# A change to a kernel

A Trainium2 kernel in Tile. Each change is traced through the code before it is run; then its result is given, and at the end why.

## The inputs

From the reference program:

~~~python
D_MODEL = 1024
BATCH = 1
SEQ = 1024
DEPTH = 2
MIX_WIDTH = D_MODEL
ATT_WIDTH = MIX_WIDTH // 2
FOURIER_WIDTH = MIX_WIDTH - ATT_WIDTH
N_HEADS = 8
HEAD_DIM = ATT_WIDTH // (2 * N_HEADS)
V_HEAD_DIM = 2 * HEAD_DIM
N_FGROUPS = 4
FGROUP_DIM = FOURIER_WIDTH // N_FGROUPS
IN_COLS = 3 * ATT_WIDTH + FOURIER_WIDTH
D_FF = ((8 * D_MODEL + 3 * 256 - 1) // (3 * 256)) * 256
Q_BLOCK = 128
LN_EPS = 1e-5
SUBLN_EPS = 1e-5
ALPHA = (2.0 * DEPTH) ** 0.25
BETA = (8.0 * DEPTH) ** -0.25
LAMBDA_STD = 0.1
kernel_name = 'hymba_diffattn_fnet_deepnorm_encoder'
_drawn_inputs = setup_inputs
def setup_inputs(seed: int = 0) -> dict:
    key = jax.random.key(seed)
    ks = jax.random.split(key, 16)
    f32 = jnp.float32
    nrm = lambda k, shape: jax.random.normal(k, shape, f32)
    return {
        'x': nrm(ks[0], (BATCH, SEQ, D_MODEL)),
        'ln_in_g': 1.0 + 0.01 * nrm(ks[1], (D_MODEL,)),
        'ln_in_b': 0.01 * nrm(ks[2], (D_MODEL,)),
        'w_in': nrm(ks[3], (DEPTH, D_MODEL, IN_COLS)) * D_MODEL ** -0.5,
        'lam_params': LAMBDA_STD * nrm(ks[4], (DEPTH, 4, HEAD_DIM)),
        'subln_g': 1.0 + 0.01 * nrm(ks[5], (DEPTH, V_HEAD_DIM)),
        'w_f': nrm(ks[6], (DEPTH, N_FGROUPS, FGROUP_DIM, FGROUP_DIM)) * FGROUP_DIM ** -0.5,
        'b_f': 0.01 * nrm(ks[7], (DEPTH, FOURIER_WIDTH)),
        'w_o': nrm(ks[8], (DEPTH, MIX_WIDTH, D_MODEL)) * (MIX_WIDTH ** -0.5 * BETA),
        'ln1_g': 1.0 + 0.01 * nrm(ks[9], (DEPTH, D_MODEL)),
        'ln1_b': 0.01 * nrm(ks[10], (DEPTH, D_MODEL)),
        'w_gu': nrm(ks[11], (DEPTH, D_MODEL, 2 * D_FF)) * D_MODEL ** -0.5,
        'w_down': nrm(ks[12], (DEPTH, D_FF, D_MODEL)) * (D_FF ** -0.5 * BETA),
        'ln2_g': 1.0 + 0.01 * nrm(ks[13], (DEPTH, D_MODEL)),
        'ln2_b': 0.01 * nrm(ks[14], (DEPTH, D_MODEL)),
    }
def setup_inputs(seed=0):
    import zlib
    import numpy as np
    out = dict(_drawn_inputs(seed))
    spreads = {}
    factors = {'ln_in_g': 4.741,
     'ln_in_b': 2.824,
     'lam_params': 4.736,
     'subln_g': 35.763,
     'b_f': 33.919,
     'ln1_g': 3.685,
     'ln1_b': 3.479,
     'ln2_g': 3.815,
     'ln2_b': 3.603}
    for name, (base, spread) in spreads.items():
        noise = np.random.default_rng([zlib.crc32(name.encode()), seed]).standard_normal(out[name].shape)
        drawn = base * np.exp(spread * noise) if base else spread * noise
        out[name] = __import__('jax').numpy.asarray(drawn.astype(out[name].dtype))
    for name, factor in factors.items():
        out[name] = (out[name] * factor).astype(out[name].dtype)
    return out
~~~

## The kernel

This version passes the check below. Parts that the changes do not touch are left out, as marked.

~~~python
import itertools
import math
from contextlib import ExitStack, nullcontext
import numpy as np
import concourse.bass as bass
import concourse.tile as tile
from concourse import mybir
from concourse.masks import make_identity
from concourse._compat import with_exitstack
F32 = mybir.dt.float32
F16 = mybir.dt.float16
F32R = mybir.dt.float32r
AF = mybir.ActivationFunctionType
ALU = mybir.AluOpType
AX = mybir.AxisListType
P = 128
S = 1024
D = 1024
DEPTH = 2
NT = S // P
ND = D // P
ATT = 512
NH = 8
HD = 32
VD = 64
NG = 4
DFF = 2816
NF = DFF // P
QW = 2
TILES = [4, 5, 6, 7, 0, 1, 2, 3]
HOLD = 5
PRE = 4, 3
OFF = [(5, 4), (5, 4), (5, 4), (4, 3)]
GROUPS = [1] + [2] * 9 + [3]
FIRST, LAST = GROUPS[0], NF - GROUPS[-1]
UNITS1 = [0, 0, 1, 2, 1, 2, 2, 0, 2, 2, 2, 2, 0, 0]
UNITS = [2] * 14
LAG = 3
LASTU = [2] * 14 + [0] * 7
EA, EB = False, True
PLAN = {("3", 0): ["L2"], ("3", 1): ["R2"],
# ... lines 42 to 47 left out
AHEAD = {("3", i) for i in range(4)}
LOOK = 4
ALPHA = (2.0 * DEPTH) ** 0.25
EPS = 1e-5
LAM_INIT = [0.8 - 0.6 * math.exp(-0.3 * l) for l in range(DEPTH)]
BIG = 3.0e38
def f32(t):
    return t.bitcast(F32)
@with_exitstack
def encoder(ctx: ExitStack, tc: tile.TileContext, x, ln_in_g, ln_in_b, w_in, lam_params, subln_g,
            w_f, b_f, w_o, ln1_g, ln1_b, w_gu, w_down, ln2_g, ln2_b, dist_c, dft_c, grp_c, qsc_c, out):
    nc = tc.nc
    sb = ctx.enter_context(tc.tile_pool(name="sb", bufs=1))
    ps = ctx.enter_context(tc.tile_pool(name="ps", bufs=1, space=bass.MemoryType.PSUM))
    dr = ctx.enter_context(tc.tile_pool(name="dr", bufs=1, space=bass.MemoryType.DRAM))
    BUFS = {"v": 8, "stk": 4, "stq": 4, "aT": 6, "E": 6, "raw": 4, "w": 2, "st": 2, "su": 2, "on": 3, "dist": 1, "ot": 1}
    cnt = [0]
    def nm(s):
        cnt[0] += 1
        return f"{s}_{cnt[0]}"
    swap = [0]
    def blk(tag, shape=(P, 1024), dt=F32):
        if tag == "s":
            swap[0] ^= 1
            tag = ("su", "st")[swap[0]]
        return sb.tile(list(shape), dt, tag=tag, name=nm(tag), bufs=BUFS[tag])
    def small(shape, tag, bufs, dt=F32):
        return sb.tile(list(shape), dt, tag=tag, name=nm(tag), bufs=bufs)
    alt = [0]
    def bank(tag=None):
        if tag is None:
            alt[0] ^= 1
            tag = ("mm", "tr")[alt[0]]
        return ps.tile([P, 512], F32, tag=tag, name=nm(tag), bufs=2)
    def dbank():
        return ps.tile([P, 1024], F32, tag="S", name=nm("S"), bufs=2)
    def load(o, i):
        nc.sync.dma_start(out=o, in_=i)
    ident = sb.tile([P, P], F32, tag="ident", name="ident")
    make_identity(nc, ident)
    zero = sb.tile([P, 2], F32, tag="zero", name="zero")
    nc.gpsimd.memset(zero, 0.0)
    for shape, tag in (([P, 2, 6], "bst"), ([P, 4], "bmv")):
        nc.gpsimd.memset(small(shape, tag, 4), 0.0)
    mhalf = sb.tile([P, 1], F32, tag="mhalf", name="mhalf")
    nc.gpsimd.memset(mhalf, -0.5)
    qsc = sb.tile([P, NH // 2], F32, tag="qsc", name="qsc")
    load(qsc, qsc_c)
    bfT = sb.tile([P, DEPTH, NG], F32, tag="bfT", name="bfT")
    subg = sb.tile([P, DEPTH], F32, tag="subg", name="subg")
    nlam = sb.tile([P, DEPTH], F32, tag="nlam", name="nlam")
    lams = sb.tile([P, DEPTH, 2], F32, tag="lams", name="lams")
    hTh = sb.tile([P, ND, S], F32R, tag="hTh", name="hTh")
    hTl = sb.tile([P, ND, S], F32R, tag="hTl", name="hTl")
    h_dram = dr.tile([NT, P, D], F32, tag="h_dram", name="h_dram")
    u_dram = dr.tile([NG, P, S], F32, tag="u_dram", name="u_dram")
    a_dram = dr.tile([NH, P, ATT], F32, tag="a_dram", name="a_dram")
    def split(hi, lo, src, hi_eng, lo_eng):
        if hi_eng is nc.scalar:
            nc.scalar.copy(hi, src)
        else:
            hi_eng.tensor_copy(out=hi, in_=src)
        lo_eng.tensor_tensor(out=lo, in0=src, in1=f32(hi), op=ALU.subtract)
    def mm3(o, ah, al, bh, bl, start, stop, more=False):
        nc.tensor.matmul(o, ah, bh, start=start, stop=False, skip_group_check=more)
        nc.tensor.matmul(o, ah, bl, start=False, stop=False, skip_group_check=more)
        return nc.tensor.matmul(o, al, bh, start=False, stop=stop, skip_group_check=more)
    def load_params():
        lamp = blk("raw", (P, DEPTH, 4 * HD))
        lamm = blk("raw", (P, DEPTH, 2, HD))
        for l in range(DEPTH):
            load(bfT[:, l, :], b_f[l].rearrange("(g p) -> p g", p=P))
            for half in range(2):
                load(subg[half * VD:(half + 1) * VD, l:l + 1], subln_g[l].rearrange("(d o) -> d o", o=1))
            load(lamp[:, l, :], lam_params[l].rearrange("a d -> (a d)").partition_broadcast(P))
        lv = lamp.rearrange("p l (a b d) -> p l a b d", a=2, b=2)
        for l in range(DEPTH):
            nc.vector.tensor_tensor(out=lamm[:, l], in0=lv[:, l, :, 0, :], in1=lv[:, l, :, 1, :], op=ALU.mult)
            nc.vector.tensor_reduce(out=lams[:, l, :], in_=lamm[:, l], op=ALU.add, axis=AX.X)
            nc.scalar.activation(lams[:, l, :], lams[:, l, :], AF.Exp)
            nc.vector.tensor_tensor(out=nlam[:, l:l + 1], in0=lams[:, l, 1:2], in1=lams[:, l, 0:1], op=ALU.subtract)
            nc.vector.tensor_scalar_add(nlam[:, l:l + 1], nlam[:, l:l + 1], -LAM_INIT[l])
            nc.vector.tensor_scalar_mul(subg[:, l:l + 1], subg[:, l:l + 1], math.sqrt(VD) * (1.0 - LAM_INIT[l]))
    def load_dist(act=False):
        dist = blk("dist", (P, 2048), F16)
        for c in range(4):
            t = blk("raw", (P, 480))
            load(t, dist_c[:, c * 480:(c + 1) * 480])
            if act:
                nc.scalar.copy(dist[:, c * 480:(c + 1) * 480], t)
            else:
                nc.vector.tensor_copy(out=dist[:, c * 480:(c + 1) * 480], in_=t)
        return dist
    def load_ln(g, b):
        t = [blk("E"), blk("E")]
        load(t[0], g.partition_broadcast(P))
        load(t[1], b.partition_broadcast(P))
        return t
    def layer_norm(r, gb, eng=None, store=None):
        st = small([P, 2, 6], "bst", 4)
        for k in range(2):
            nc.vector.bn_stats(out=st[:, k, :], in_=r[:, k * 512:(k + 1) * 512])
        mv = small([P, 4], "bmv", 4)
        nc.vector.bn_aggr(out=mv[:, 0:2], in_=st)
        rs, nmr = mv[:, 2:3], mv[:, 3:4]
        nc.vector.tensor_scalar_add(rs, mv[:, 1:2], EPS)
        nc.gpsimd.tensor_tensor(out=rs, in0=rs, in1=mhalf, op=ALU.pow)
        nc.vector.tensor_scalar(out=nmr, in0=mv[:, 0:1], scalar1=rs, scalar2=-1.0, op0=ALU.mult, op1=ALU.mult)
        for c in [slice(0, D)] if store is None else [slice(0, D // 2), slice(D // 2, D)]:
            nc.scalar.activation(r[:, c], r[:, c], AF.Identity, bias=nmr, scale=rs)
            nc.vector.tensor_tensor(out=r[:, c], in0=r[:, c], in1=gb[0][:, c], op=ALU.mult)
            (eng or nc.gpsimd).tensor_tensor(out=r[:, c], in0=r[:, c], in1=gb[1][:, c], op=ALU.add)
            if store is not None:
                load(store[:, c], r[:, c])
    def transpose_in(r, i):
        for half in range(2):
            pt = bank("tr").rearrange("p (a b) -> p a b", a=4)
            for j in range(4):
                c = (half * 4 + j) * P
                nc.tensor.transpose(pt[:, j, :], r[:, c:c + P], ident)
            hi = hTh[:, half * 4:half * 4 + 4, i * P:(i + 1) * P]
            lo = hTl[:, half * 4:half * 4 + 4, i * P:(i + 1) * P]
            split(hi, lo, pt, nc.scalar, nc.vector)
    VH = 256
    def load_v(l):
        ts = []
        for k in range(4):
            t = blk("E", (P, 2, 2, VH), F32R)
            raw = blk("raw", (P, 2, VH))
            load(raw, w_in[l, k * 256:(k + 1) * 256, 2 * ATT:2 * ATT + VH].rearrange("(a p) c -> p a c", p=P))
            split(t[:, 0], t[:, 1], raw, nc.scalar, nc.vector if k % 2 and l == 0 else nc.gpsimd)
            ts.append(t)
        return ts
    def proj_v(i, ws):
        o = bank('mm')[:, 0:VH]
        sl = slice(i * P, (i + 1) * P)
        for dt in range(ND):
            w = ws[dt // 2]
            mm3(o, hTh[:, dt, sl], hTl[:, dt, sl], w[:, 0, dt % 2, :], w[:, 1, dt % 2, :], dt == 0, dt == ND - 1)
        t = blk("v", (P, 4, 4, VD), F32R)
        src = o.rearrange("p (a b d) -> p a b d", a=2, b=2)
        split(t[:, 0:2, 0::3, :], t[:, 0:2, 1:3, :], src, nc.scalar, nc.vector)
        return t
    def load_w128(l, c0, tag="w"):
        wh = blk(tag, (P, ND, P), F32R)
        wl = blk(tag, (P, ND, P), F32R)
        for part in range(2):
            raw = blk("raw", (P, 4, P))
            load(raw, w_in[l, part * 512:part * 512 + 512, c0:c0 + P].rearrange("(a p) c -> p a c", p=P))
            split(wh[:, part * 4:part * 4 + 4, :], wl[:, part * 4:part * 4 + 4, :], raw, nc.scalar, nc.gpsimd)
        return wh, wl
    def proj_t(wh, wl, half, o):
        sl = slice(half * 512, half * 512 + 512)
        for dt in range(ND):
            anchor[1] = mm3(o, wh[:, dt, :], wl[:, dt, :], hTh[:, dt, sl], hTl[:, dt, sl], dt == 0, dt == ND - 1)
            if dt < ND - 1:
                yield
    def proj_qk(l, pair, stacks):
        srcs = []
        parts = [(qk, half) for qk in range(2) for half in range(2)]
        if pair == 0:
            parts = [(qk, half) for half in ((1, 0) if l else (0, 1)) for qk in range(2)]
        ready = {}
        for n, (qk, half) in enumerate(parts):
            if qk not in ready:
                wh, wl = load_w128(l, qk * ATT + pair * P, "aT" if pair == 0 and qk else "w")
                ready[qk] = wh, wl, blk("s", (P, S), F32R), blk("s", (P, S), F32R)
            wh, wl, hi, lo = ready[qk]
            o = bank("mm")
            sl = slice(half * 512, half * 512 + 512)
            yield from proj_t(wh, wl, half, o)
            if qk == 0:
                sc = qsc[:, pair:pair + 1]
                nc.scalar.activation(hi[:, sl], o, AF.Copy, scale=sc)
                nc.vector.scalar_tensor_tensor(out=lo[:, sl], in0=o, scalar=sc, in1=f32(hi[:, sl]),
                                               op0=ALU.mult, op1=ALU.subtract)
            else:
                split(hi[:, sl], lo[:, sl], o, nc.scalar, nc.vector)
# ... lines 226 to 230 left out
        for c in range(4):
            for qk in range(2):
                t = blk(("stk", "stq")[qk], (P, S), F32R)
                for j in range(4):
                    load(f32(t[j * HD:(j + 1) * HD, :]), f32(srcs[qk][j][c * HD:(c + 1) * HD, :]))
                stacks[qk].append(t)
        yield
    def proj_vt(l, pair, vs):
        wh, wl = load_w128(l, 2 * ATT + pair * P)
        for half in range(2):
            o = bank("mm")
            yield from proj_t(wh, wl, half, o)
            t = blk("raw", (P, 512))
            nc.scalar.copy(t, o)
            yield
            pt = bank("mm").rearrange("p (a b d) -> p a b d", a=4, b=2)
            for j in range(4):
                nc.tensor.transpose(pt[:, j], t[:, j * P:(j + 1) * P], ident)
            for j in range(4):
                v = vs[half * 4 + j]
                split(v[:, pair, 0::3, :], v[:, pair, 1:3, :], pt[:, j], nc.scalar, nc.vector)
    def proj_u(l, g):
        wh, wl = load_w128(l, 3 * ATT + g * P)
        o = bank("mm")
        yield from proj_t(wh, wl, 0, o)
        um = blk("raw", (P, 512))
        nc.scalar.copy(um, o)
        yield
        o = bank("mm")
        yield from proj_t(wh, wl, 1, o)
        up = blk("on", (P, 512))
        nc.vector.tensor_tensor(out=up, in0=o, in1=um, op=ALU.add)
        nc.vector.scalar_tensor_tensor(out=um, in0=o, scalar=-1.0, in1=um, op0=ALU.mult, op1=ALU.add)
        yield
        def tt(o, a, b, op):
            nc.gpsimd.tensor_tensor(out=o, in0=a, in1=b, op=op)
        def one(o, a):
            nc.gpsimd.tensor_copy(out=o, in_=a)
        add, sub = ALU.add, ALU.subtract
        f = blk("raw", (P, 512))
        tt(f[:, 1:256], um[:, 1:256], um[:, 257:512][:, ::-1], sub)
        one(f[:, 0:1], um[:, 0:1])
        tt(f[:, 256:511], um[:, 1:256], um[:, 257:512][:, ::-1], add)
        one(f[:, 511:512], um[:, 256:257])
        load(u_dram[g][:, 0:512], f)
        f = um
        tt(f[:, 256:512], up[:, 0:256], up[:, 256:512], add)
        v = up[:, 0:256]
        tt(v, v, up[:, 256:512], sub)
        tt(f[:, 1:128], v[:, 1:128], v[:, 129:256][:, ::-1], sub)
        one(f[:, 0:1], v[:, 0:1])
        tt(f[:, 128:255], v[:, 1:128], v[:, 129:256][:, ::-1], add)
        one(f[:, 255:256], v[:, 128:129])
        load(u_dram[g][:, 512:1024], f)
        yield
    anchor = [None, None]
    def step(gen):
        with tc.issue_after(anchor[0].ins):
            next(gen, None)
    def scores(blk_, c):
        h, qt, stacks = blk_["h"], blk_["qt"], blk_["stacks"]
        qs, ks = stacks[0][(h % 2) * 2 + c], stacks[1][(h % 2) * 2 + c]
        s = dbank()
        for half in range(2):
            anchor[0] = nc.tensor.matmul(s[:, half * 512:half * 512 + 512], qs[:, qt * P:qt * P + P],
                                         ks[:, half * 512:half * 512 + 512], start=True, stop=True)
        blk_["s"].append(s)
    def bias_min(blk_, c):
        h, qt, s = blk_["h"], blk_["qt"], blk_["s"][c]
        mn = small([P, 1], "mn", 8)
        e = blk("E")
        nc.vector.tensor_tensor_reduce(
            out=e, in0=s, in1=blk_["dist"][:, 896 - P * qt:896 - P * qt + S], op0=ALU.add, op1=ALU.min,
            scale=2.0 ** -(h + 1), scalar=BIG, accum_out=mn)
        blk_["mn"].append(mn)
        blk_["e"].append(e)
    def expo(blk_, c):
        if c == 0:
            blk_["z"] = small([P, 2], "z", 8)
        e = blk_["e"][c]
        nc.scalar.activation(e, e, AF.Exp, bias=blk_["mn"][c], scale=-1.0, accum_out=blk_["z"][:, c:c + 1])
    def combine(blk_):
        z, es, n = blk_["z"], blk_["e"], blk_["n"]
        rho = small([P, 1], "rho", 6)
        nc.vector.reciprocal(rho, z[:, 1:2])
        nc.vector.tensor_scalar(out=rho, in0=rho, scalar1=z[:, 0:1], scalar2=nlam[:, blk_["l"]:blk_["l"] + 1],
                                op0=ALU.mult, op1=ALU.mult)
        z2 = blk_["head"]["z2"][:, blk_["qt"]:blk_["qt"] + 1]
        nc.gpsimd.tensor_tensor(out=z2, in0=z[:, 0:1], in1=z[:, 0:1], op=ALU.mult)
        if n % OFF[n // 16][0] < OFF[n // 16][1]:
            nc.gpsimd.tensor_scalar(out=es[1], in0=es[1], scalar1=rho, scalar2=1.0, op0=ALU.mult, op1=ALU.mult)
            nc.gpsimd.tensor_tensor(out=es[0], in0=es[0], in1=es[1], op=ALU.add)
        else:
            nc.vector.scalar_tensor_tensor(out=es[0], in0=es[1], scalar=rho, in1=es[0], op0=ALU.mult, op1=ALU.add)
    def transpose_a(blk_, kh):
        pt = bank("tr").rearrange("p (a b) -> p a b", a=4)
        for j in range(4):
            c0 = (kh * 4 + j) * P
            anchor[0] = nc.tensor.transpose(pt[:, j, :], blk_["e"][0][:, c0:c0 + P], ident)
        blk_["pt"].append(pt)
    def evac_hi(blk_, kh):
        grp, qq = blk_["grp"], blk_["n"] % QW
        if qq == 0:
            grp["aT"].append([blk("aT", (P, 4, QW * P), F32R) for _ in range(2)])
        nc.scalar.copy(grp["aT"][kh][0][:, :, qq * P:qq * P + P], blk_["pt"][kh])
    def evac_lo(blk_, kh):
        qs = slice((blk_["n"] % QW) * P, (blk_["n"] % QW) * P + P)
        hi, lo = blk_["grp"]["aT"][kh]
        nc.vector.tensor_tensor(out=lo[:, :, qs], in0=blk_["pt"][kh], in1=f32(hi[:, :, qs]), op=ALU.subtract)
    def attn_v(blk_, kh):
        grp, h = blk_["grp"], blk_["h"]
        if kh == 0:
            grp["o"] = bank("mm")
        o = grp["o"][:, :QW * P]
        for kt in range(kh * 4, kh * 4 + 4):
            vt = blk_["vs"][kt].rearrange("p a b d -> p (a b d)")[:, h * P:(h + 1) * P]
            for part in range(2):
                nc.tensor.matmul(o, vt, grp["aT"][kh][part][:, kt % 4, :], start=(kt == 0 and part == 0),
                                 stop=(kt == NT - 1 and part == 1))
    def evac_o(blk_):
        grp = blk_["grp"]
        grp["ot"] = blk_["ot"][:, (blk_["n"] // QW) % 2, :]
        nc.scalar.copy(grp["ot"], grp["o"][:, :QW * P])
    def transpose_o(blk_):
        grp = blk_["grp"]
        grp["po"] = bank("mm").rearrange("p (a b) -> p a b", a=4)
        for qq in range(QW):
            nc.tensor.transpose(grp["po"][:, qq, :], grp["ot"][:, qq * P:qq * P + P], ident)
    def fold_o(blk_):
        pt, hd = blk_["grp"]["po"], blk_["head"]
        if "onat" not in hd:
            full = blk("on", (P, NT + 1, VD))
            hd["full"], hd["onat"] = full, full[:, 1:, :]
            if blk_["h"] == NH - 1:
                nc.gpsimd.memset(full[:, 0, :], 0.0)
        q0 = blk_["qt"] - (QW - 1)
        dst = hd["onat"][:, q0:q0 + QW, :]
        nc.scalar.copy(dst, pt[:, 0:QW, VD:2 * VD])
        nc.vector.tensor_tensor(out=dst, in0=pt[:, 0:QW, 0:VD], in1=dst, op=ALU.add)
    def norm_a(hd, q0, n):
        onat = hd["onat"][:, q0:q0 + n, :]
        sq = blk("on", (P, n, VD))
        nc.gpsimd.tensor_tensor(out=sq, in0=onat, in1=onat, op=ALU.mult)
        rs = small([P, n], "rs", 2)
        nc.vector.tensor_reduce(out=rs, in_=sq, op=ALU.add, axis=AX.X)
        nc.vector.scalar_tensor_tensor(out=rs, in0=hd["z2"][:, q0:q0 + n], scalar=EPS * VD, in1=rs, op0=ALU.mult,
                                       op1=ALU.add)
        nc.gpsimd.tensor_tensor(out=rs, in0=rs, in1=mhalf.broadcast_to([P, n]), op=ALU.pow)
        nc.gpsimd.tensor_tensor(out=onat, in0=onat, in1=rs.unsqueeze(2).broadcast_to([P, n, VD]), op=ALU.mult)
    def emit_half(l, h, hd, half):
        rows = slice((h % 2) * VD, (h % 2) * VD + VD)
        pt = bank("tr")
        for j in range(4):
            k = half * 4 + j
            if h % 2 == 0:
                nc.tensor.transpose(pt[rows, j * P:(j + 1) * P], hd["onat"][:, k, :], ident)
            else:
                win = hd["full"].rearrange("p k d -> p (k d)")[:, k * VD:(k + 2) * VD]
                nc.tensor.transpose(pt[:, j * P:(j + 1) * P], win, ident)
        g = subg[rows, l:l + 1]
        sl = slice(half * 512, half * 512 + 512)
        nc.scalar.activation(hTh[rows, h // 2, sl], pt[rows, :], AF.Copy, scale=g)
        nc.vector.scalar_tensor_tensor(out=hTl[rows, h // 2, sl], in0=pt[rows, :], scalar=g,
                                       in1=f32(hTh[rows, h // 2, sl]), op0=ALU.mult, op1=ALU.subtract)
    def reload(l, pair):
        g = subg[:, l:l + 1]
        for half in range(2):
# ... lines 398 to 408 left out
    def attention(l, vs, dist, first):
# ... lines 410 to 430 left out
        NB = len(blocks)
        def at(k, odd=False):
            return [blocks[k]] if 0 <= k < NB and (not odd or k % QW == QW - 1) else []
# ... lines 434 to 491 left out
        for h, hd, half in late:
# ... lines 493 to 496 left out
    def fourier(l):
# ... lines 498 to 508 left out
        def matrices():
            for j in range(3):
                o = bank("mm")
                nc.tensor.matmul(o, gt[:, j, :], wf.rearrange("p g d -> p (g d)"), start=True, stop=True)
                cs = slice((j % 2) * 512, (j % 2) * 512 + 512)
                split(hTh[:, 2 + j // 2, cs], hTl[:, 2 + j // 2, cs], o, nc.scalar, nc.vector)
                yield
        fold, spec, mids = {}, {}, {}
        def rows(g):
            lh, ll = [blk("s" if g % 2 else "w", (P, 8, P), F32R) for _ in range(2)]
            for half in range(2):
                f = blk("raw", (P, 512))
                load(f, u_dram[g][:, half * 512:half * 512 + 512])
                pt = bank("mm").rearrange("p (a b) -> p a b", a=4)
                for j in range(4):
                    nc.tensor.transpose(pt[:, j, :], f[:, j * P:(j + 1) * P], ident)
                hs_ = slice(half * 4, half * 4 + 4)
                split(lh[:, hs_, :], ll[:, hs_, :], pt, nc.scalar, nc.vector)
                yield
            fold[g] = lh, ll
        def columns(g):
            lh, ll = fold.pop(g)
            def dft(o, terms):
                for n, (k, c0, w) in enumerate(terms):
                    mm3(o, lh[:, k, :], ll[:, k, :], tab[0][:, c0:c0 + w], tab[1][:, c0:c0 + w], n == 0,
                        n == len(terms) - 1)
# ... lines 535 to 555 left out
        def mat(g, a, c0):
            return [t[:, a, c0 + g * P:c0 + (g + 1) * P] for t in (hTh, hTl)]
        def evac(g, view, src):
            dh, dl, bias = view(hTh[:, 4 + g, :]), view(hTl[:, 4 + g, :]), bfT[:, l, g:g + 1]
            nc.scalar.activation(dh, src, AF.Identity, bias=bias)
            nc.vector.scalar_tensor_tensor(out=dl, in0=src, scalar=bias, in1=f32(dh), op0=ALU.add, op1=ALU.subtract)
        def channels(g):
            fh, fl = spec.pop(g)
            A = mat(g, 2, 0)
            for rev in range(2):
                B = mat(g, 3, 0) if rev else mat(g, 2, 512)
# ... lines 567 to 581 left out
        for g in range(NG):
            A = mat(g, 2, 0)
# ... lines 584 to 587 left out
    def reloads(l):
        for pair in range(3):
            reload(l, pair)
            yield
# ... lines 592 to 594 left out
        gb = None
# ... lines 596 to 607 left out
        def part(i, o, ns):
            sl = slice(i * P, (i + 1) * P)
            for n in ns:
                e = order[n]
                for half in range(2):
                    cs = slice(half * 512, half * 512 + 512)
                    mm3(o[:, cs], hTh[:, e, sl], hTl[:, e, sl], ws[n][0][:, cs], ws[n][1][:, cs], n == 0, n == ND - 1)
                yield
        def close(i, o):
            r = blk("v")
            load(r, h_dram[i])
            nc.vector.scalar_tensor_tensor(out=r, in0=r, scalar=ALPHA, in1=o, op0=ALU.mult, op1=ALU.add)
            layer_norm(r, gb, nc.vector if i >= NT - 2 else None)
            hs.append(r)
            if i == 3:
                up.prepare()
            if i >= 2:
                up.operands(i - 2)
# ... lines 626 to 649 left out
    H = 512
    T0, T1 = slice(0, H), slice(H, 2 * H)
    K0, K1 = slice(0, 4), slice(4, 8)
    ORDER = [2, 4, 5, 3, 6, 1, 7]
    LEFT = {1: ("00", "11", ALU.add), 2: ("01", "11", ALU.add), 3: ("00", None, None), 4: ("11", None, None),
            5: ("00", "10", ALU.add), 6: ("01", "00", ALU.subtract), 7: ("10", "11", ALU.subtract)}
    SUMS = {1: [("g0", 1), ("u1", 1)], 2: [("u0", 1), ("u1", -1)], 3: [("g1", 1), ("u1", 1)],
            4: [("g0", 1), ("u0", 1)], 5: [("g0", -1), ("g1", 1)], 6: [("u1", 1)], 7: [("g0", 1)]}
    class Up:
        def __init__(self, l, hs):
            self.l, self.hs = l, hs
            self.raw, self.left, self.open = {}, {}, set()
        def operand(self, src, hi, lo):
            pt = bank().rearrange("p (a b) -> p a b", a=4)
            for j in range(4):
                nc.tensor.transpose(pt[:, j, :], src[:, j * P:(j + 1) * P], ident)
            split(hi, lo, pt, nc.scalar, nc.vector)
        def prepare(self):
            t = blk("dist", (P, 2, H))
            self.temp, self.wraw = t[:, 0].rearrange("p (a b) -> p a b", a=4), [t[:, 1], blk("ot", (P, H))]
            self.load(0)
            for m in ORDER[:2]:
                self.produce(0, m, "aT")
            names = [(6, "E"), (6, "E"), (1, "aT"), (1, "aT"), (7, "E"), (7, "aT")]
            self.cross = {1: [], 6: [], 7: []}
            for m, tag in names:
                self.cross[m].append([blk(tag, (P, 2, H), F32R) for _ in range(2)])
        def begin(self):
            t = blk("su"), blk("su")
            self.sum = {"g0": t[0][:, T0], "u0": t[0][:, T1], "g1": t[1][:, T0], "u1": t[1][:, T1]}
        def right(self, m, kt):
            if m in self.cross:
                t = self.cross[m][kt // 2]
                return t[0][:, kt % 2, :], t[1][:, kt % 2, :]
            k, c = {2: (kt, T0), 4: (4 + kt, T0), 5: (4 + kt, T1), 3: (kt, T1)}[m]
            return hTh[:, k, c], hTl[:, k, c]
        def operands(self, i):
            r, sl = self.hs[i], slice(i * P, (i + 1) * P)
            first, second = (T0, T1) if i < 4 else (T1, T0)
            kf, ks = (K0, K1) if i < 4 else (K1, K0)
            self.operand(r[:, first], hTh[:, kf, sl], hTl[:, kf, sl])
            t = blk("raw", (P, H))
            nc.gpsimd.tensor_tensor(out=t, in0=r[:, second], in1=r[:, first], op=ALU.subtract)
            self.operand(t, hTh[:, ks, sl], hTl[:, ks, sl])
            if i < 4:
                return
            self.sums(i, ((6, T0, T0), (1, T0, T1)))
        def sums(self, i, what):
            r, q, cs = self.hs[i], self.hs[i - 4], slice((i - 4) * P, (i - 3) * P)
            for m, a, b in what:
                t = blk("raw" if m != 1 else "on", (P, H))
                (nc.vector if m == 1 else nc.gpsimd).tensor_tensor(out=t, in0=q[:, a], in1=r[:, b], op=ALU.add)
                pt = bank().rearrange("p (a b) -> p a b", a=4)
                for j in range(4):
                    nc.tensor.transpose(pt[:, j, :], t[:, j * P:(j + 1) * P], ident)
                for k in range(2):
                    hi, lo = self.cross[m][k]
                    split(hi[:, :, cs], lo[:, :, cs], pt[:, 2 * k:2 * k + 2, :], nc.scalar, nc.vector)
        def load(self, j):
            for name, tag in (("01", "on"), ("11", "raw"), ("00", "raw"), ("10", "on")):
                k, c = int(name[0]), int(name[1])
                t = blk(tag, (P, 4, P))
                c0 = c * DFF + j * P
                load(t, w_gu[self.l, k * H:k * H + H, c0:c0 + P].rearrange("(a p) c -> p a c", p=P))
                self.raw[j, name] = t
        def produce(self, j, m, tag="stk"):
            a, b, op = LEFT[m]
            t = blk(tag, (P, 2, 4, P), F32R)
            src = self.raw[j, a]
            if b is not None:
                if m in (2, 5):
                    src = self.temp
                nc.gpsimd.tensor_tensor(out=src, in0=self.raw[j, a], in1=self.raw[j, b], op=op)
            split(t[:, 0], t[:, 1], src, nc.scalar, nc.gpsimd)
            self.left[j, m] = t
        def product(self, j, m, acts):
            o = bank()
            t = self.left.pop((j, m))
            for kt in range(4):
                bh, bl = self.right(m, kt)
                anchor[0] = mm3(o, t[:, 0, kt, :], t[:, 1, kt, :], bh, bl, kt == 0, kt == 3)
            for name, sign in SUMS[m]:
                dst = self.sum[name]
                if name not in self.open:
                    self.open.add(name)
                    nc.scalar.activation(dst, o, AF.Copy, scale=float(sign))
                else:
                    nc.vector.tensor_tensor(out=dst, in0=dst, in1=o, op=ALU.add if sign > 0 else ALU.subtract)
            if m == 3:
                nc.scalar.activation(self.sum["g1"], self.sum["g1"], AF.Silu)
# ... lines 740 to 742 left out
            if m not in (1, 7):
                return
            c, x = (T1, "1") if m == 1 else (T0, "0")
            g, u = self.sum["g" + x], self.sum["u" + x]
            if FIRST <= j <= LAST:
                nc.vector.tensor_tensor(out=self.place(j, x), in0=u, in1=g, op=ALU.mult)
                return
            if m == 1:
                tag = "stq" if j else "st"
                acts[j] = blk(tag, (P, S), F32R), blk(tag, (P, S), F32R)
            nc.vector.tensor_tensor(out=u, in0=u, in1=g, op=ALU.mult)
            split(acts[j][0][:, c], acts[j][1][:, c], u, nc.scalar, nc.vector)
        def raws(self):
            q = [blk("stq") for _ in range(4)]
            self.A = [q[0][:, T0], q[1][:, T0], q[2][:, T0], q[3][:, T0], q[3][:, T1]]
            self.B = {"12": q[0][:, T1], "T": q[1][:, T1], "11": q[2][:, T1], "21": self.wraw[0], "22": self.wraw[1]}
        def slot(self, n, name):
            return self.A[(["11", "22", "21", "12", "S"].index(name) - n) % 5]
        def place(self, j, x):
            n, c = (j - FIRST) // 2, (j - FIRST) % 2
            return self.slot(n, str(int(x) + 1) + str(2 - c))
    CHAIN = [("2", "11"), ("1", "11"), ("6", "12"), ("7", "22"), ("4", "21"), ("5", "22"), ("3", "12")]
    def down7(l, hs, up, pairs):
        B = up.B
        def fetch(n, name):
            if n < len(pairs):
                j, c = pairs[n] + 2 - int(name[0]), int(name[1]) - 1
                load(B[name], w_down[l, j * P:(j + 1) * P, c * H:c * H + H])
        def comb(o, a, b, op, eng=None):
            (eng or nc.gpsimd).tensor_tensor(out=o, in0=a, in1=b, op=op)
        add, sub = ALU.add, ALU.subtract
        operands = {}
        LEFT7 = {"1": "11", "6": "11", "7": "21", "4": "22", "5": "S", "3": "12", "2": "12"}
        RIGHT7 = {"1": "11", "6": "T", "7": "12", "4": "T", "5": "11", "3": "22", "2": "21"}
        DONE7 = {"7": "12", "5": "11", "3": "22"}
        def left(n, p):
            t = blk("st", (P, 2, H), F32R)
            split(t[:, 0], t[:, 1], up.slot(n, LEFT7[p]), nc.scalar, nc.vector if EA else nc.gpsimd)
            operands[n, p, 0] = t
        def right(n, p):
            t = blk("w", (P, 2, H), F32R)
            split(t[:, 0], t[:, 1], B[RIGHT7[p]], nc.scalar, nc.vector if EB else nc.gpsimd)
            operands[n, p, 1] = t
            if p in DONE7:
                fetch(n + 1, DONE7[p])
        def sums(n, what):
            A = {k: up.slot(n, k) for k in ("11", "12", "21", "22", "S")}
            for name, eng in what:
                if name == "S1":
                    comb(A["S"], A["21"], A["22"], add, eng)
                if name == "S2":
                    comb(A["11"], A["S"], A["11"], sub, eng)
# ... lines 795 to 808 left out
        NEXT = {a[0]: b[0] for a, b in zip(CHAIN, CHAIN[1:] + CHAIN[:1])}
        def act(n, p, i):
            for op in PLAN.get((p, i), ()):
                m = n + 1 if (p, i) in AHEAD else n
                if m >= len(pairs):
                    continue
                if op[0] == "L":
                    left(m, op[1])
                elif op[0] == "R":
                    right(m, op[1])
                else:
                    sums(m, ((op[:2], nc.vector if op[2:] == "v" else nc.gpsimd),))
        for i in range(4):
            act(-1, "3", i)
        for t, (n, p, c) in enumerate(seq):
            for k, i in enumerate((0, 2, 1, 3)):
                if p in "152" and i % 2 == 0:
                    if i == 0:
                        os = []
                    os.append(dbank())
                at, bt = operands[n, p, 0], operands[n, p, 1]
                o = os[i // 2][:, (i % 2) * H:(i % 2) * H + H]
                sl = slice(i * P, (i + 1) * P)
                up.unit = mm3(o, at[:, 0, sl], at[:, 1, sl], bt[:, 0], bt[:, 1], p in "152", True, p not in "152")
                dst = hs[i + (4 if c[0] == "2" else 0)][:, T0 if c[1] == "1" else T1]
                nc.vector.tensor_tensor(out=dst, in0=o, in1=dst, op=ALU.add)
                act(n, p, k)
                yield
    def ffn(l, hs, up, finish, ahead):
        def load_down(group):
            wd = {}
            for half in range(2):
                for j in group:
                    t = blk("stk" if len(group) == 3 and (half or j == group[2]) else "w", (P, 2, H), F32R)
                    raw = up.wraw[len(wd) % 2]
                    load(raw, w_down[l, j * P:(j + 1) * P, half * H:half * H + H])
                    split(t[:, 0], t[:, 1], raw, nc.scalar, nc.vector if half == 0 else nc.gpsimd)
                    wd[j, half] = t
            return wd
        def down(group, wd, first, order):
            last = None
            for u, (i, half) in enumerate(order):
                sl = slice(i * P, (i + 1) * P)
                cs = slice(half * H, half * H + H)
                tail = l == DEPTH - 1 and not first
                if u % 2 == 0 and not tail:
                    pair = dbank()
                o = bank() if tail else pair[:, (u % 2) * H:(u % 2) * H + H]
                for n, j in enumerate(group):
                    w = wd[j, half]
                    with tc.issue_after(last.ins) if last and tail else nullcontext():
                        last = mm3(o, acts[j][0][:, sl], acts[j][1][:, sl], w[:, 0], w[:, 1], n == 0,
                                   n == len(group) - 1)
                if first:
                    nc.vector.scalar_tensor_tensor(out=hs[i][:, cs], in0=hs[i][:, cs], scalar=ALPHA, in1=o,
                                                   op0=ALU.mult, op1=ALU.add)
                else:
                    nc.vector.tensor_tensor(out=hs[i][:, cs], in0=o, in1=hs[i][:, cs], op=ALU.add)
                yield i, half
        seq = [(j, m) for j in range(NF) for m in ORDER]
        made = 2
        j, acts = 0, {}
        up.raws()
        up.unit, lagged = None, []
        for n, size in enumerate(GROUPS):
            if n == 1:
                units = down([0], wd, True, [(i, half) for half in range(2) for i in range(NT)])
            elif n == 2:
                units = down7(l, hs, up, list(range(FIRST, LAST, 2)))
            for k in range(size * len(ORDER)):
                jj, m = seq[(j * len(ORDER)) + k]
                pos = j * len(ORDER) + k
                if m == ORDER[2] and jj + 1 < NF:
                    up.load(jj + 1)
                while made < len(seq) and made < pos + LOOK:
                    up.produce(*seq[made])
                    made += 1
                if pos > 1:
                    prev = lagged[-LAG] if len(lagged) >= LAG else None
                    with tc.issue_after(prev.ins) if prev else nullcontext():
                        up.product(jj, m, acts)
                for _ in range(0 if n == 0 else UNITS1[k] if n == 1 else (UNITS if size == 2 else LASTU)[k]):
                    step(units)
                lagged.append(up.unit)
                if size == 3 and k == 14:
                    acts[LAST] = blk("st", (P, S), F32R), blk("st", (P, S), F32R)
                    for x, c in (("1", T1), ("0", T0)):
                        split(acts[LAST][0][:, c], acts[LAST][1][:, c], up.place(LAST, x), nc.scalar, nc.vector)
            if n == 0:
                wd = load_down([0])
                for name in ("11", "12", "21", "22"):
                    r0, c0 = (FIRST + 2 - int(name[0])) * P, (int(name[1]) - 1) * H
                    load(up.B[name], w_down[l, r0:r0 + P, c0:c0 + H])
            j += size
        done = list(range(LAST, NF))
        wd = load_down(done)
        gb, extra = ahead()
        for i, half in down(done, wd, False, [(i, half) for i in TILES for half in range(2)]):
            if half:
                finish(i, hs[i], gb)
        return extra
    def enter(i, r):
        load(h_dram[i], r)
        transpose_in(r, i)
    rs = [blk("v") for _ in range(NT)]
    for i in range(NT):
        load(rs[i], x[i * P:(i + 1) * P, :])
        if i == 0:
            gb = load_ln(ln_in_g, ln_in_b)
        if i == 2:
            wv = load_v(0)
    for i in range(NT):
        layer_norm(rs[i], gb)
        enter(i, rs[i])
    load_params()
    dist = load_dist()
    for l in range(DEPTH):
        order = TILES if l else list(range(NT))
        vs = {i: proj_v(i, wv) for i in order[:PRE[l]]}
        stacks = [[], []]
        gen = proj_qk(l, 0, stacks)
        for _ in range(2):
            for x_ in gen:
                if x_ == "part":
                    break
        vs.update({i: proj_v(i, wv) for i in order[PRE[l]:HOLD]})
        for _ in gen:
            pass
        with tc.issue_after(anchor[1].ins):
            vs.update({i: proj_v(i, wv) for i in order[HOLD:]})
        hs, up = attention(l, vs, dist, stacks)
        def finish(i, r, gb, l=l, hs=hs):
            dst = out[i * P:(i + 1) * P, :] if l == DEPTH - 1 else h_dram[i]
            layer_norm(r, gb, nc.vector if i in ((2, 3) if l < DEPTH - 1 else (1, 2, 3)) else None, dst if i == TILES[-1] else None)
            if i != TILES[-1]:
                load(dst, r)
            if l == DEPTH - 1:
                return
            n = TILES.index(i)
            for k in TILES[n - 2:n - 1] if n < NT - 1 else TILES[n - 2:]:
                transpose_in(hs[k], k)
        def ahead(l=l):
            gb = load_ln(ln2_g[l], ln2_b[l])
            return gb, (load_v(l + 1), load_dist(True)) if l + 1 < DEPTH else (None, None)
        wv, dist = ffn(l, hs, up, finish, ahead)
def _tables():
    p = np.arange(P)[:, None]
    xx = np.arange(1920)[None, :]
    dist = np.abs(p - (xx - 896)).astype(np.float32)
    def cs(fn, ns, ss):
        a = (np.asarray(ns, np.int64)[:, None] * np.asarray(ss, np.int64)[None, :]) % S
        return fn(2.0 * np.pi * a / S)
    def tiles(t):
        return [t[i:i + P] for i in range(0, len(t), P)]
    r2, r4 = np.arange(256), np.arange(P)
    ee = np.concatenate([cs(np.cos, r2, 4 * r4), cs(np.sin, r2, 4 * r4)], axis=1)
    ee[:, P] = np.where(r2 % 2, -1.0, 1.0)
    dft = np.concatenate(
        tiles(cs(np.cos, r2, 2 * r2 + 1)) + tiles(cs(np.sin, r2 + 1, 2 * r2 + 1))
        + [cs(np.cos, r4, 4 * r4 + 2), cs(np.sin, r4 + 1, 4 * r4 + 2)] + tiles(ee), axis=1).astype(np.float32)
    c = np.arange(P, dtype=np.int64)
    a = 2.0 * np.pi * ((c[:, None] * c[None, :]) % P) / P
    sc = 1.0 / math.sqrt(P * S)
    grp = np.concatenate([np.cos(a) * sc, -np.sin(a) * sc, np.sin(a) * sc], axis=1).astype(np.float32)
    head = np.arange(P)[:, None] // VD + 2 * np.arange(NH // 2)[None, :]
    qsc = (-(HD ** -0.5) * 2.0 ** (head + 1)).astype(np.float32)
    return {"dist_c": dist, "dft_c": dft, "grp_c": grp, "qsc_c": qsc}
_INS = ["x", "ln_in_g", "ln_in_b", "w_in", "lam_params", "subln_g", "w_f", "b_f", "w_o", "ln1_g", "ln1_b",
        "w_gu", "w_down", "ln2_g", "ln2_b"]
def kernel(**inputs):
    import concourse.bacc as bacc
    from concourse.bass_utils import run_bass_kernel_spmd
    nc = bacc.Bacc("TRN2", target_bir_lowering=False, num_devices=1, dynamic_dma_scratch_size=1024)
    arrays, args = {}, []
    for name in _INS:
# ... lines 984 to 987 left out
        args.append(nc.dram_tensor(f"in_{name}", a.shape, mybir.dt.from_np(a.dtype), kind="ExternalInput").ap())
    for name, a in _tables().items():
        arrays[f"in_{name}"] = a
        args.append(nc.dram_tensor(f"in_{name}", a.shape, mybir.dt.from_np(a.dtype), kind="ExternalInput").ap())
    args.append(nc.dram_tensor("out_0", (S, D), F32, kind="ExternalOutput").ap())
    with tile.TileContext(nc, schedule_with_timeline_sim=True) as tc:
        encoder(tc, *args)
    r = run_bass_kernel_spmd(nc, [arrays], core_ids=[0])
    return np.ascontiguousarray(r.results[0]["out_0"]).reshape(1, S, D)
~~~

## The check

Each version is built for the chip and then run in the instruction-level simulator with its race detector on. The run must end, and the outputs must be finite and agree with the reference within bounds. A version can fail by a data race, a semaphore race, a deadlock, NaN or inf, wrong values, a read of memory that it has not written, or a refusal by the build. The simulator fills memory that was never written with NaN and refuses most reads of bytes that still belong to an earlier tile. Tile gives a tile its slot at its first write; tiles of one tag take their slots in the order in which the code first writes them, while other ready work may be reordered; a deadlock over slots is found when the kernel is built. The race detector takes semaphore waits and drains, with what follows from them, as order. Queue order serves between TensorE's matmuls and transposes, except in the row-tile case below; on another engine it does not order a compute instruction's write after an earlier compute instruction's read, whatever the distance. It also counts as data races, when nothing orders them, two engines on one PSUM bank and 32-partition quadrant, reads included; two matmuls from different row tiles of one tiling mode into one bank and quadrant; and two Pool instructions in which different Q7 cores both read or both write the same 16 partitions, the cores being counted from each operand's start partition. A wait on an engine's compute instruction covers its earlier compute instructions. Most reads of SBUF or PSUM bytes last written under another tensor's name are refused, padding included.

## Change 1, to the kernel above

~~~diff
--- before.py
+++ after.py
@@ -92,7 +92,6 @@
     mhalf = sb.tile([P, 1], F32, tag="mhalf", name="mhalf")
     nc.gpsimd.memset(mhalf, -0.5)
     qsc = sb.tile([P, NH // 2], F32, tag="qsc", name="qsc")
-    load(qsc, qsc_c)
     bfT = sb.tile([P, DEPTH, NG], F32, tag="bfT", name="bfT")
     subg = sb.tile([P, DEPTH], F32, tag="subg", name="subg")
     nlam = sb.tile([P, DEPTH], F32, tag="nlam", name="nlam")
@@ -115,10 +114,8 @@
     def load_params():
         lamp = blk("raw", (P, DEPTH, 4 * HD))
         lamm = blk("raw", (P, DEPTH, 2, HD))
+        load(qsc, qsc_c)
         for l in range(DEPTH):
-            load(bfT[:, l, :], b_f[l].rearrange("(g p) -> p g", p=P))
-            for half in range(2):
-                load(subg[half * VD:(half + 1) * VD, l:l + 1], subln_g[l].rearrange("(d o) -> d o", o=1))
             load(lamp[:, l, :], lam_params[l].rearrange("a d -> (a d)").partition_broadcast(P))
         lv = lamp.rearrange("p l (a b d) -> p l a b d", a=2, b=2)
         for l in range(DEPTH):
@@ -127,7 +124,6 @@
             nc.scalar.activation(lams[:, l, :], lams[:, l, :], AF.Exp)
             nc.vector.tensor_tensor(out=nlam[:, l:l + 1], in0=lams[:, l, 1:2], in1=lams[:, l, 0:1], op=ALU.subtract)
             nc.vector.tensor_scalar_add(nlam[:, l:l + 1], nlam[:, l:l + 1], -LAM_INIT[l])
-            nc.vector.tensor_scalar_mul(subg[:, l:l + 1], subg[:, l:l + 1], math.sqrt(VD) * (1.0 - LAM_INIT[l]))
     def load_dist(act=False):
         dist = blk("dist", (P, 2048), F16)
         for c in range(4):
@@ -159,6 +155,57 @@
             (eng or nc.gpsimd).tensor_tensor(out=r[:, c], in0=r[:, c], in1=gb[1][:, c], op=ALU.add)
             if store is not None:
                 load(store[:, c], r[:, c])
+    NR = 3 * ND + DEPTH
+    def load_rows():
+        t = blk("on", (P, P))
+        for j, v in enumerate((ln_in_g, ln_in_b)):
+            load(t[j * ND:j * ND + ND, :], v.rearrange("(j p) -> j p", p=P))
+        load(t[2 * ND:3 * ND, :], b_f.rearrange("l (g p) -> (l g) p", p=P))
+        for half in range(2):
+            load(t[3 * ND:NR, half * VD:(half + 1) * VD], subln_g)
+        return t
+    def spread_ln(t):
+        pt = bank("tr")
+        nc.tensor.transpose(pt[:, 0:NR], t[0:NR, :], ident[0:NR, 0:NR])
+        cols = blk("on", (P, NR))
+        nc.scalar.copy(cols, pt[:, 0:NR])
+        ob, og = dbank(), dbank()
+        for k, o in ((0, og), (1, ob)):
+            w = blk("stq", (P, ND, P))
+            col = cols[:, k * ND:k * ND + ND].unsqueeze(2).broadcast_to([P, ND, P])
+            if k:
+                nc.gpsimd.tensor_copy(out=w, in_=col)
+            else:
+                nc.scalar.copy(w, col)
+            for j in range(ND):
+                nc.tensor.transpose(o[:, j * P:(j + 1) * P], w[:, j, :], ident)
+        b = blk("E")
+        nc.scalar.copy(b, ob)
+        nc.gpsimd.tensor_copy(out=bfT.rearrange("p l g -> p (l g)"), in_=cols[:, 2 * ND:3 * ND])
+        for l in range(DEPTH):
+            nc.gpsimd.tensor_scalar(out=subg[:, l:l + 1], in0=cols[:, 3 * ND + l:3 * ND + l + 1],
+                                    scalar1=math.sqrt(VD) * (1.0 - LAM_INIT[l]), scalar2=1.0, op0=ALU.mult,
+                                    op1=ALU.mult)
+        return og, b
+    turn = [None]
+    def enter_norm(r, gb, i):
+        st = small([P, 2, 6], "bst", 4)
+        with tc.issue_after(turn[0].ins) if turn[0] else nullcontext():
+            for k in range(2):
+                nc.vector.bn_stats(out=st[:, k, :], in_=r[:, k * 512:(k + 1) * 512])
+        mv = small([P, 4], "bmv", 4)
+        nc.vector.bn_aggr(out=mv[:, 0:2], in_=st)
+        rs = mv[:, 2:3]
+        nc.vector.tensor_scalar_add(rs, mv[:, 1:2], EPS)
+        nc.gpsimd.tensor_tensor(out=rs, in0=rs, in1=mhalf, op=ALU.pow)
+        for k, c in enumerate([slice(0, D // 2), slice(D // 2, D)] if i < 2 else [slice(0, D)]):
+            turn[0] = nc.vector.scalar_tensor_tensor(out=r[:, c], in0=r[:, c], scalar=mv[:, 0:1], in1=gb[0][:, c],
+                                                     op0=ALU.subtract, op1=ALU.mult)
+            nc.scalar.activation(r[:, c], r[:, c], AF.Copy, scale=rs)
+            if i == 0 or i == 1 and k:
+                turn[0] = nc.vector.tensor_tensor(out=r[:, c], in0=r[:, c], in1=gb[1][:, c], op=ALU.add)
+            else:
+                nc.gpsimd.tensor_tensor(out=r[:, c], in0=r[:, c], in1=gb[1][:, c], op=ALU.add)
     def transpose_in(r, i):
         for half in range(2):
             pt = bank("tr").rearrange("p (a b) -> p a b", a=4)
@@ -912,16 +959,17 @@
         transpose_in(r, i)
     rs = [blk("v") for _ in range(NT)]
     for i in range(NT):
-        load(rs[i], x[i * P:(i + 1) * P, :])
         if i == 0:
-            gb = load_ln(ln_in_g, ln_in_b)
-        if i == 2:
+            rows_ = load_rows()
+            for c in (slice(0, D // 2), slice(D // 2, D)):
+                load(rs[i][:, c], x[i * P:(i + 1) * P, c])
+            gb = spread_ln(rows_)
             wv = load_v(0)
+        else:
+            load(rs[i], x[i * P:(i + 1) * P, :])
     for i in range(NT):
-        layer_norm(rs[i], gb)
+        enter_norm(rs[i], gb, i)
         enter(i, rs[i])
-    load_params()
-    dist = load_dist()
     for l in range(DEPTH):
         order = TILES if l else list(range(NT))
         vs = {i: proj_v(i, wv) for i in order[:PRE[l]]}
@@ -932,6 +980,9 @@
                 if x_ == "part":
                     break
         vs.update({i: proj_v(i, wv) for i in order[PRE[l]:HOLD]})
+        if l == 0:
+            load_params()
+            dist = load_dist(True)
         for _ in gen:
             pass
         with tc.issue_after(anchor[1].ins):
~~~

### Trace

**1. The hunks in order.**
- (a) `load(qsc, qsc_c)` is removed from the setup.
- (b) `load_params` gains `load(qsc, qsc_c)` and loses the `bfT` and `subg` loads; a later hunk removes the `subg` scaling.
- (c) New `load_rows` and `spread_ln` use tags "on", "tr", "S", "stq", "E" and write `bfT` and `subg`.
- (d) New `enter_norm` uses "bst", "bmv" and an `issue_after` chain on VectorE through `turn`.
- (e) In the entry loop, the rows load comes first, tile 0 of `x` comes in two halves, and `wv` is loaded at i == 0. `enter_norm` replaces `layer_norm`.
- (f) `load_params()` and `load_dist()` leave the place before the layer loop. They now run inside it at l == 0, after two stretches of `gen` and the second `proj_v` batch, with `load_dist(True)`.

**2. Rows tile, (c).** NR = 3·8 + 2 = 26. Rows 0–7 hold ln_in_g, 8–15 hold ln_in_b, 16–23 hold b_f as (l g) = 2·4, and 24–25 hold subln_g, once in columns 0–63 and once in 64–127. Does the transpose read anything unwritten? `nc.tensor.transpose(pt[:, 0:NR], t[0:NR, :], ident[0:NR, 0:NR])` reads exactly rows 0–25, all 128 columns, and every one is loaded. `cols` then copies the 26 columns written. The read set equals the write set.

**3. Spreading gamma and beta.** `w[p, j, q] = cols[p, k*8 + j]`. The transpose of `w[:, j, :]` puts g[j·128 + p] at column j·128 + p of every partition, which is the broadcast required. j = 0 fills columns 0–127, j = 3 ends at 511 (end of the first bank), and j = 7 ends at 1023. No transpose crosses a bank. The Pool copy reads `cols` and writes `w`, both in SBUF, so Pool does not touch PSUM; `ob` is evacuated by `nc.scalar.copy(b, ob)`.

**4. Slots for these.** "S" has two slots: `og` is written first, then `ob`, and both are free at that time. `og` remains held until the eighth `enter_norm`; the next printed `dbank` users are the scores in attention, after those reads. "stq" takes two of four. "on" takes two of three. "E" takes one for `b` and four for `load_v(0)`, five of six. No wait needs something queued behind itself, so no slot cycle appears.

**5. bfT and subg.** Is the old scaling kept? `scalar1=math.sqrt(VD) * (1.0 - LAM_INIT[l])` is applied in the Pool `tensor_scalar`, from `cols[:, 24 + l]`. Partitions 0–63 and 64–127 both carry subln_g, as the old two half loads did. `bfT` columns (l g) match rows 16–23. Both tensors are complete before any layer starts, so their later readers have a writer earlier in the code.

**6. enter_norm.** The value is (r − mean)·g, then times rs by `AF.Copy, scale=rs`, then plus b: algebraically the same normalisation. Operands of `scalar_tensor_tensor`: `r` is SBUF and `gb[0]` is PSUM. The Trainium skill's PSUM page limits a VectorE instruction to one tensor input from PSUM and says pointer scalars do not count, so this is legal. `mv[:, 3:4]` is not read. Pool's add reads `r` and `gb[1]`, both SBUF.

**7. The turn chain.** For i = 0, `turn[0]` is None and a nullcontext is used. It then becomes the second-half add of tile 0. For i = 1 the `bn_stats` pair comes after that add; the last `turn` is again the second-half add. For i = 2 to 7 it is the single `scalar_tensor_tensor`. Each edge points to an earlier VectorE instruction. Its inputs (Pool's pow, ScalarE's scaling) depend only on the same tile's earlier VectorE work, so no cycle arises. "bst" and "bmv" with four slots are released by tile i−4, whose instructions precede.

**8. Where qsc is written and first read, (a), (b), (f).** After the change the only printed write of `qsc` is `load(qsc, qsc_c)` in `load_params`. The question is whether any reader is traced before it.

At l == 0 the order is: `vs = {... order[:4]}`, then `gen = proj_qk(0, 0, stacks)`, then

`for _ in range(2): for x_ in gen: if x_ == "part": break`

then `proj_v` for order[4:5], and only then `load_params()`.

Running `proj_qk` by hand with l = 0, pair = 0: `parts` is rebuilt by `for half in (0, 1) for qk in range(2)`, giving (0,0), (1,0), (0,1), (1,1). At n = 0, qk = 0 and half = 0. The generator loads `wh, wl`, takes the four operand tiles, and runs `yield from proj_t(...)`. For dt = 0 to 6 that yields a bare None, which is not "part", so the inner loop continues. After dt = 7, `proj_t` returns and the body runs

`sc = qsc[:, pair:pair + 1]`
`nc.scalar.activation(hi[:, sl], o, AF.Copy, scale=sc)`

followed by the VectorE `scalar_tensor_tensor(... scalar=sc ...)`. Both read `qsc[:, 0:1]`.

**9. Can the left-out lines save it?** Lines 226 to 230 of `proj_qk` are left out. They lie after the `split` in the `else` branch, so any "part" yielded there comes after the n = 0 activation. No printed line before that point yields "part". If it were never yielded, the first inner loop would exhaust the generator, and still more reads would precede the load. Under either reading, at least one ScalarE and one VectorE read of `qsc` are traced before the first write.

Could scheduling place the DMA first? Tile derives dependencies in the traced order: a read before a write makes the DMA wait for the read, not the reverse. No earlier memset of `qsc` exists; in the setup only `ident`, `zero`, `mhalf`, "bst" and "bmv" are filled. The old code had the load in the setup, before every layer.

**10. The other moved reads.** `nlam` and `dist` are also written in (f). Their printed readers, `combine` and `bias_min`, run in attention, which is called after `load_dist(True)`. `load_params` takes "raw" tiles between parts of `gen`; those `raw` users have traced releases. The "dist" tag has one slot, with no earlier user at l == 0. Nothing fails here.

**11. Forecast.** The gamma and beta spreading, the PSUM operand and the `turn` chain close. The fault is `qsc`: its slot has never been written when `nc.scalar.activation(hi[:, sl], o, AF.Copy, scale=sc)` takes it as a scale, on every schedule that keeps the traced dependencies. The memory is NaN-filled, so NaN in Q would be the consequence, but the read of unwritten bytes itself is met first. The forecast is a refused read of memory never written, with a build-time stop over a tile read before its first write as the lesser alternative.

Verdict before the run: it reads memory that it has not written, or goes out of bounds (chance of passing: 3 in 100).

### Result

The version read memory that it had not written, or went out of bounds.

~~~text
RuntimeError: Attempt to read data for sbuf tensor qsc_76 (id: 11) accessed memory that's uninitialized
~~~

## Trying a fix

Steps 8 and 9 found this fault. The message's `qsc_76` is the tile `qsc`, tagged "qsc", read as a scale in `proj_qk` before `load_params` loads it. The load has to be traced before `gen` first runs; directly after the entry loop suffices.

~~~diff
--- before.py
+++ after.py
@@ -115,5 +115,4 @@
         lamp = blk("raw", (P, DEPTH, 4 * HD))
         lamm = blk("raw", (P, DEPTH, 2, HD))
-        load(qsc, qsc_c)
         for l in range(DEPTH):
             load(lamp[:, l, :], lam_params[l].rearrange("a d -> (a d)").partition_broadcast(P))
@@ -971,4 +970,5 @@
         enter_norm(rs[i], gb, i)
         enter(i, rs[i])
+    load(qsc, qsc_c)
     for l in range(DEPTH):
         order = TILES if l else list(range(NT))
~~~

The single write of `qsc` is now traced before every reader, so Tile makes the first scale read wait for the DMA. The tile has its own tag and one use, so no slot is added and no space total changes. `nlam`, `dist`, `bfT` and `subg` already have writers ahead of their printed readers. The remaining risk is a second fault hidden so far, such as a slot wait over "raw" around the moved `load_params`. Chance of passing: 87 in 100.

The patched version passed the check.

The run confirms that the unwritten read is gone and that the feared wait around "raw" stops nothing; the patched version was not run on a chip. The patch cures the fault: the scale is now the loaded constant. It gives up only the load's place inside `load_params`, and the load still leaves the setup. Directly after `rows_ = load_rows()` would also come ahead of every reader.

## Why change 1 failed

Tile takes dependencies in traced order, so a load traced after a read waits for that read and cannot supply it. That an activation may not read its scale from unwritten memory is a rule of the check. Before the change, the load in the setup protected these lines. A chip would be harmed too, by the code: Q for the first part would be scaled by whatever bytes the slot held. The chip was not run.

The trace in hindsight. The forecast was right, and steps 8 and 9 decided it. Step 9 bounded the left-out lines 226 to 230 rather than guessing, since they follow the `split` branch. Step 7 holds too, as do the counts: 26 rows, column 24 + l for `subg`, five of six "E" slots. The first result settles that the build raised no stop. Step 10's view of `nlam` and `dist` rests partly on left-out attention lines; the patched version, which leaves their writes where the change put them, passed.

To carry over. When a constant's load is moved into a helper that is called later, find every reader, those in generators already advanced before that call included, and check that the load is traced ahead of the first one.
